# A change to a kernel

A Trainium2 kernel in raw Bass. Each change is traced through the code before it is run; then its result is given, and at the end why.

## The inputs

From the reference program:

~~~python
D_MODEL = 1024
BATCH = 1
SEQ = 256
DEPTH = 2
GRID_W = 64
CTX_LEN = 256
N_MIXERS = 3
ADA_CHUNKS = 6
NORM_EPS = 1e-6
CONV_KERNEL = 31
DA_HEAD_DIM = 64
DA_HEADS = D_MODEL // (2 * DA_HEAD_DIM)
DA_Q_BLOCK = 128
ROPE_THETA = 10000.0
ROPE_FREQS = DA_HEAD_DIM // 4
GDN_DK = 128
GDN_DV = 128
GDN_HEADS = D_MODEL // GDN_DK
GDN_SHORT_CONV = 5
GDN_CHUNK = 64
GDN_QK_W = GDN_HEADS * GDN_DK
GDN_V_W = GDN_HEADS * GDN_DV
GDN_CONV_CH = 2 * GDN_QK_W + GDN_V_W
GDN_IN_W = GDN_CONV_CH + GDN_V_W + 4 * GDN_HEADS
N_EXPERTS = 16
N_GROUPS = 4
GROUP_SIZE = N_EXPERTS // N_GROUPS
TOP_K = 2
D_EXPERT = 512
kernel_name = 'hybrid_conv_diffattn_gdn_moe_dit'
~~~

The reference program's inputs, by name, type and shape:

~~~text
x: float32 [1, 256, 1024]
c: float32 [1, 1024]
ctx: float32 [1, 256, 1024]
c_ctx: float32 [1024]
ada_w: float32 [2, 1024, 6144]
ada_b: float32 [2, 6144]
norm_mix_g: float32 [2, 1024]
norm_ffn_g: float32 [2, 1024]
final_norm_g: float32 [1024]
conv_pw1_w: float32 [1, 1024, 2048]
conv_pw1_b: float32 [1, 2048]
conv_dw_w: float32 [1, 31, 1024]
conv_dw_b: float32 [1, 1024]
conv_ln_g: float32 [1, 1024]
conv_ln_b: float32 [1, 1024]
conv_pw2_w: float32 [1, 1024, 1024]
conv_pw2_b: float32 [1, 1024]
diff_w_qkv: float32 [1, 1024, 3072]
diff_lambda: float32 [1, 4, 64]
diff_subln_g: float32 [1, 128]
diff_w_o: float32 [1, 1024, 1024]
gdn_w_in: float32 [0, 1024, 4128]
gdn_conv_w: float32 [0, 5, 3072]
gdn_a_log: float32 [0, 2, 8]
gdn_dt_bias: float32 [0, 2, 8]
gdn_norm_g: float32 [0, 128]
gdn_w_o: float32 [0, 1024, 1024]
router_w: float32 [1024, 16]
router_b: float32 [16]
moe_w_gate: float32 [2, 16, 1024, 512]
moe_w_up: float32 [2, 16, 1024, 512]
moe_w_down: float32 [2, 16, 512, 1024]
~~~

## The kernel

This version passes the check below. Parts that the changes do not touch are left out, as marked.

~~~python
from contextlib import ExitStack
import math
import numpy as np
import concourse.bass as bass
from concourse import mybir
F32 = mybir.dt.float32
I32 = mybir.dt.int32
U32 = mybir.dt.uint32
ALU = mybir.AluOpType
ACT = mybir.ActivationFunctionType
AX = mybir.AxisListType
P = 128
D = 1024
KC = D // P
SEQ, CTX = 256, 256
NTOK = SEQ + CTX
NT = NTOK // P
DEPTH = 2
ADA = 6
MODC = ADA * KC
TAPS = 31
PAD = TAPS // 2
UW = SEQ + 2 * PAD
HEADS = 8
HD = 64
E = 16
GROUPS = 4
GS = E // GROUPS
FE = 512
FC = FE // P
EPS = 1e-6
LAM_INIT = 0.8 - 0.6 * math.exp(-0.3 * 1)
SCALE = HD ** -0.5
GRID_W = 64
FREQS = HD // 4
THETA = 10000.0
OVER = 2 * NTOK // (P + 1)
PIECE = KC * FE
RING = 6
BIG = 1e30
QW = 32
QUADS = P // QW
C_ID, C_MEAN, C_HEAD, C_ONE, C_BEFORE, C_ROT = (P * k for k in range(6))
C_COS = 6 * P
C_SIN = C_COS + SEQ
C_EKEY = C_SIN + SEQ
C_GKEY = C_EKEY + NT * E
C_PASS = C_GKEY + NT * GROUPS
C_EXP = C_PASS + OVER * E
C_SEL = C_EXP + OVER * E
C_SELE = C_SEL + 2
C_END = C_SELE + E
STEPS = ("free", "turned", "rows", "gate_up", "silu", "act", "act_turned", "act_rows", "down", "out")
A_ADA, A_C, A_CC, A_PW1 = 0, DEPTH * MODC, DEPTH * MODC + KC, DEPTH * MODC + 2 * KC
B_MIX, B_FFN, B_FIN, B_DWB, B_LNG, B_LNB, B_PW2, B_SUB = 0, 16, 32, 40, 48, 56, 64, 72
B_ROWS = 73
TM = [P, P // 2]
MH = P // 2
ADA_PC = ADA * D // FE
REST = [("ada", 0, n) for n in range(4, ADA_PC)] + [("ada", 1, n) for n in range(ADA_PC)]
SEQ_A = ([(("ada", 0, 0), 4), (("ada", 0, 1), 5), (("ada", 0, 2), 0), (("ada", 0, 3), 1),
# ... lines 62 to 65 left out
SEQ_B = [(("qkv", 0, n), slot) for n, slot in zip((0, 2, 4, 1, 3, 5), (0, 1, 4, 5, 2, 3))] + [(("wo", 0, 0), 0), (("wo", 0, 1), 1)]
SETS = [((0, 1, 4), (5, 2, 3)), ((4, 5, 2), (3, 0, 1))]
FILL = [range(n, n + 2) for n in range(4, 12, 2)] + [range(n, n + 3) for n in range(12, 24, 3)]
UNITS = 2 * HEADS
PLAN = []
# ... lines 71 to 97 left out
def constants():
# ... lines 99 to 103 left out
    c[:, C_ONE:C_ONE + P] = 1.0
    c[:, C_BEFORE:C_BEFORE + P] = i[:, None] < i[None, :]
    half = (i // FREQS) % 2
    for m in range(P):
        if half[m]:
            c[m - FREQS, C_ROT + m] = 1.0
        else:
            c[m + FREQS, C_ROT + m] = -1.0
    axis, f = (i // (2 * FREQS)) % 2, i % FREQS
    tok = np.arange(SEQ)
    inv = (THETA ** (-np.arange(FREQS, dtype=np.float64) / FREQS)).astype(np.float32)
    pos = np.where(axis[:, None] == 0, tok[None, :] // GRID_W, tok[None, :] % GRID_W).astype(np.float32)
    ang = pos * inv[f][:, None]
    c[:, C_COS:C_COS + SEQ] = np.cos(ang)
    c[:, C_SIN:C_SIN + SEQ] = np.sin(ang)
    c[:, C_EKEY:C_EKEY + NT * E] = np.tile(E - np.arange(E), NT)
    c[:, C_GKEY:C_GKEY + NT * GROUPS] = np.tile(GROUPS - np.arange(GROUPS), NT)
    c[:, C_PASS:C_PASS + OVER * E] = np.repeat(np.arange(OVER), E)
    c[:, C_EXP:C_EXP + OVER * E] = np.tile(np.arange(E), OVER)
    for s in range(2):
        c[s::QW, C_SEL + s] = 1.0
    for e in range(E):
        c[e::QW, C_SELE + e] = 1.0
    return c
def build(nc, a, out):
    with ExitStack() as ctx:
        def sb(name, shape, dt=F32):
            return ctx.enter_context(nc.sbuf_tensor(name, shape, dt))
        def sem(name):
            return ctx.enter_context(nc.semaphore(name))
        ring = sb("ring", [P, RING, PIECE])
        X = sb("X", [P, KC, NTOK])
        H = sb("H", [P, KC, NTOK])
        UB = sb("UB", [P, KC * 2 * UW])
        V = sb("V", [P, KC * NTOK])
        W = sb("W", [P, NT * D])
        cst = sb("cst", [P, C_END])
        rowsA = sb("rowsA", [P, P])
        rowsB = sb("rowsB", [P, P])
        colA = sb("colA", [P, P])
        colB = sb("colB", [P, B_ROWS])
        cw = sb("cw", [P, KC, 32])
        rw = sb("rw", [P, KC, QW])
        rb = sb("rb", [P, E])
        sc = sb("sc", [P, KC, QW])
        mod = [sb(f"mod{l}", [P, MODC, 2]) for l in range(DEPTH)]
        modA = sb("modA", [P, 2, KC, 2])
        gb2 = sb("gb2", [P, KC, 2])
        R = sb("R", [P, NTOK])
# ... lines 153 to 163 left out
        oh = sb("oh", [P, 2, NT, E])
        pair = sb("pair", [P, 2, NT, E])
        g4 = sb("g4", [P, 10, NT * GROUPS])
        t1 = sb("t1", [P, 12, NT])
        wk = sb("wk", [P, 2, NT])
        slot = sb("slot", [P, 2 * NT], I32)
        ints = sb("ints", [P, 2, 24])
        offI = sb("offI", [P, 24], I32)
        numI = sb("numI", [P, E], I32)
        cum = sb("cum", [P, 2, 8 + E])
        ov = sb("ov", [P, 4, OVER * E])
        ovf = sb("ovf", [P, 2, 8])
        ovI = sb("ovI", [P, 3, 8], I32)
        novI = sb("novI", [P, 1], I32)
        zrow = sb("zrow", [P, D])
        ps = ctx.enter_context(nc.psum_tensor("ps", [P, 8, 512], F32))
        tap_rows = H[:, 0:2, :].rearrange("p j t -> p (j t)")
        U = UB[:, :].rearrange("p (j s w) -> p j s w", j=KC, s=2)
        Vt = V[:, :].rearrange("p (j t) -> p j t", j=KC)
# ... lines 183 to 190 left out
        Q = UB[:, 0:HEADS * SEQ].rearrange("p (h t) -> p h t", h=HEADS)
        pr = UB[:, HEADS * SEQ:HEADS * SEQ + 4 * NTOK].rearrange("p (b c t) -> p b c t", b=2, c=2)
        K = Vt
        O = Q
        OF = UB[:, 0:HEADS * SEQ]
        aT = [x.rearrange("p (k t) -> p k t", k=NT) for x in (sg[:, :, :].rearrange("p a b -> p (a b)"), zrow[:, :])]
        adaR = zrow[:, :].rearrange("p (b n) -> p b n", b=2)
        HR = H[:, 0:4, :].rearrange("p j t -> p (j t)")
        Hs = nc.dram_tensor("token_rows", (2 * NTOK + P, D), F32, kind="Internal").ap()
        Ys = nc.dram_tensor("expert_rows", (2 * NTOK + P, D), F32, kind="Internal").ap()
        def C(at, n=P):
            return cst[:, at:at + n]
        ident, mean, head_mean, ones, before, rot = (C(k) for k in (C_ID, C_MEAN, C_HEAD, C_ONE, C_BEFORE, C_ROT))
        w_in = [sem(f"w_in{s}") for s in range(RING + 1)]
        cst_in, vec_in, x_in, rw_in, lam_in = (sem(n) for n in ("cst_in", "vec_in", "x_in", "rw_in", "lam_in"))
        vecA_in = sem("vecA_in")
        vec_t, vec_c = sem("vec_t"), sem("vec_c")
        x_t, x_c = sem("x_t"), sem("x_c")
        c_silu = sem("c_silu")
# ... lines 210 to 222 left out
        fin_t, fin_c, out_w = sem("fin_t"), sem("fin_c"), sem("out_w")
        hs_pad = sem("hs_pad")
        lam_s, lam_e = sem("lam_s"), sem("lam_e")
        eps_r, root = sem("eps_r"), sem("root")
        ROOTS = {"mix0": 1, "ln": 2, "ffn0": 3, "mix1": 4, "heads": 5, "ffn1": 9, "fin": 10}
        n_sq, n_ms, n_hr, n_h = sem("n_sq"), sem("n_ms"), sem("n_hr"), sem("n_h")
        NORM = {k: i for i, k in enumerate(("mix0", "ffn0", "mix1", "ffn1", "fin"))}
        def chunk_done(eng, s, name, k):
            eng.wait_ge(s, NORM[name] * KC + k + 1)
        class Moe:
            def __init__(self, l):
                def s(k):
                    return sem(f"m{l}_{k}")
                self.route_p, self.route_c, self.route_t, self.score_r, self.pair_r, self.rank_p = (
                    s(k) for k in ("route_p", "route_c", "route_t", "score_r", "pair_r", "rank_p"))
                self.slot_r, self.over_r = s("slot_r"), s("over_r")
                self.rows_t, self.rows_c, self.scat = s("rows_t"), s("rows_c"), s("scat")
                self.h_in = [s("h_in0"), s("h_in1")]
                self.h_t, self.h_c = s("h_t"), s("h_c")
                self.gate_p, self.gate_s, self.act_r, self.down_p, self.y_c = (
                    [s(f"{k}{h}") for h in range(TM[l] // MH)] for k in ("gate_p", "gate_s", "act_r", "down_p", "y_c"))
                self.act_t, self.act_c = s("act_t"), s("act_c")
                self.y_out, self.y_free = s("y_out"), s("y_free")
                self.end = s("end")
                self.o_step, self.o_in, self.o_w, self.o_out = (s(k) for k in ("o_step", "o_in", "o_w", "o_out"))
                self.y_in = [s("y_in0"), s("y_in1")][0:l and 1 or 2]
                self.w1_r = s("w1_r")
                self.mix_r, self.mix_t, self.mix_x = (s(k) for k in ("mix_r", "mix_t", "mix_x"))
        moes = [Moe(l) for l in range(DEPTH)]
        VECS = 9
        TL = [NT, SEQ // P]
        T0 = [0, CTX // P]
        def piece_src(kind, l, n):
            cols = slice(n * FE, (n + 1) * FE)
            w = {"ada": a["ada_w"][l], "pw1": a["conv_pw1_w"][0], "pw2": a["conv_pw2_w"][0],
                 "qkv": a["diff_w_qkv"][0], "wo": a["diff_w_o"][0]}[kind]
            return w[:, cols].rearrange("(j p) n -> p j n", p=P)
        def slot_tile(slot):
            return W[:, :] if slot == RING else ring[:, slot, :]
        def piece(key):
            return slot_tile(PLACE[key][0]).rearrange("p (j n) -> p j n", j=KC)
        def landed(eng, key):
            eng.wait_ge(w_in[PLACE[key][0]], 16 * (PLACE[key][1] + 1))
# ... lines 266 to 280 left out
        def expert_landed(eng, l, b, k, i):
            slot, n, _ = PLACE[("moe", l, b, k)]
            eng.wait_ge(w_in[slot], i * 16 + 16 * (n + 1))
        def gate_out(h):
            return ps[0:MH, h, :]
        def up_out(h):
            return ps[MH:P, h, :]
        def acts(x, h):
            return x[h * MH:(h + 1) * MH, :]
        def down_out(h):
            return ps[:, 3 + h, :]
        def y_part(b, h):
            return yrow[:, b, h * 512:(h + 1) * 512]
        def write_rows(pool, b, h, r, s):
            for c in range(2):
                pool.dma_start(Ys[bass.ds(r + h * MH, MH), c * 512:(c + 1) * 512],
                               y_part(b, h)[c * MH:(c + 1) * MH, :]).then_inc(s, 16)
        def with_half(eng, h, e, run, skip):
            if h == 0:
                run()
                return
            n = eng.value_load(numI[0:1, bass.ds(e, 1)], min_val=0, max_val=2 * NTOK)
            with eng.If(n > MH):
                run()
            with eng.Else():
                skip()
        def step_done(eng, m, j, step):
            eng.wait_ge(m.o_step, j * len(STEPS) + (STEPS.index(step) + 1))
        def rotated(r):
            is_k, g = divmod(r % 8, 4)
            h = 4 * (r // 8) + g
            return K[:, h, CTX:NTOK] if is_k else Q[:, h, :]
        def gate_tile(s):
            return ring[:, s, :].rearrange("p (j n) -> p j n", j=KC)
        def down_tile(s):
            return ring[:, s, :].rearrange("p (j n) -> p j n", j=FC)
        block = ctx.enter_context(nc.Block())
        @block.sync
        def _(sp):
            def free(key):
                if PLACE[key][2] is not None:
                    sems, n = last_read[PLACE[key][2]]
                    for s in sems if isinstance(sems, list) else [sems]:
                        sp.wait_ge(s, n)
            def load(key):
                free(key)
                if PLACE[key][0] == RING and PLACE[key][1] == 0:
                    sp.wait_ge(x_t, KC)
                kind, l, m = key
                sp.dma_start(piece(key), piece_src(kind, l, m)).then_inc(w_in[PLACE[key][0]], 16)
            def expert_srcs(l, e):
                return [a["moe_w_gate"][l].rearrange("e (p j) n -> e p (j n)", j=KC)[e],
                        a["moe_w_up"][l].rearrange("e (p j) n -> e p (j n)", j=KC)[e],
                        a["moe_w_down"][l].rearrange("e (p j) n -> e p (j n)", j=FC)[e]]
            def experts(l):
                m = moes[l]
                for b in range(2):
                    for k, src in enumerate(expert_srcs(l, b)):
                        free(("moe", l, b, k))
                        slot = SETS[l][b][k]
                        sp.dma_start(ring[:, slot, :], src).then_inc(w_in[slot], 16)
                M = TM[l]
                sp.wait_ge(m.slot_r, 1)
                for b in range(2):
                    r = sp.value_load(offI[0:1, b:b + 1], min_val=0, max_val=2 * NTOK)
                    sp.wait_ge(m.scat, 32 * TL[l])
                    sp.wait_ge(hs_pad, 32)
                    sp.dma_start(hrow[0:M, b, :], Hs[bass.ds(r, M), :]).then_inc(m.h_in[b], 16)
                r = sp.value_load(offI[0:1, 2:3], min_val=0, max_val=2 * NTOK)
                sp.wait_ge(m.h_t, 2)
                sp.dma_start(hrow[0:M, 0, :], Hs[bass.ds(r, M), :]).then_inc(m.h_in[0], 16)
                with sp.Fori(0, E // 2 - 1) as i:
                    for b in range(2):
                        for k, src in enumerate(expert_srcs(l, i * 2 + (2 + b))):
                            if k == 0:
                                for s in m.gate_p:
                                    sp.wait_ge(s, i * 2 + (b + 1))
                            elif k == 2:
                                r = sp.value_load(offI[0:1, bass.ds(i * 2 + (b + 3), 1)], min_val=0, max_val=2 * NTOK)
                                sp.wait_ge(m.scat, 32 * TL[l])
                                sp.wait_ge(m.h_t, i * 4 + (2 * b + 4))
                                sp.dma_start(hrow[0:M, 1 - b, :], Hs[bass.ds(r, M), :]).then_inc(m.h_in[1 - b], 16)
                                for s in m.down_p:
                                    sp.wait_ge(s, i * 2 + (b + 1))
                            slot = SETS[l][b][k]
                            sp.dma_start(ring[:, slot, :], src).then_inc(w_in[slot], 16)
                sp.wait_ge(m.h_in[0], 16 * (E // 2 + 1))
                sp.wait_ge(m.over_r, 1)
                n_over = sp.value_load(novI[0:1, 0:1], min_val=0, max_val=OVER)
                with sp.If(n_over > 0):
                    with sp.Fori(0, n_over) as j:
                        e = sp.value_load(ovI[0:1, 0, bass.ds(j, 1)], min_val=0, max_val=E - 1)
                        step_done(sp, m, j, "free")
                        for k, src in enumerate(expert_srcs(l, e)):
                            sp.dma_start(ring[:, SETS[l][0][k], :], src).then_inc(m.o_w, 16)
                    sp.wait_ge(m.end, 1)
                with sp.Else():
                    sp.nop()
# ... lines 379 to 392 left out
            for t in range(2):
                sp.dma_start(out[0, t * P:(t + 1) * P, :], Wt[:, t, :]).then_inc(out_w, 16)
            sp.wait_ge(out_w, 32)
        @block.gpsimd
        def _(pool):
            pool.memset(UB[:, :], 0.0).then_inc(pad_z, 1)
            pool.wait_ge(ada_t, DEPTH * ADA_PC)
            pool.memset(zrow[:, :], 0.0).then_inc(pad_z, 1)
            pool.wait_ge(pad_z, 2)
            for rows in (Hs, Ys):
                pool.dma_start(rows[2 * NTOK:2 * NTOK + P, :], zrow[:, :]).then_inc(hs_pad, 16)
            def experts(l):
                m = moes[l]
                T, M, NH = TL[l], TM[l], TM[l] // MH
                pool.wait_ge(m.slot_r, 1)
                for t in range(T):
                    pool.wait_ge(m.rows_c, 2 * (t + 1))
                    for k in range(2):
                        pool.indirect_dma_start(
                            Hs[:, :], bass.IndirectOffsetOnAxis(ap=slot[:, k * NT + t:k * NT + t + 1].bitcast(U32), axis=0),
                            Wt[:, t, :], None).then_inc(m.scat, 16)
                if l == 0:
                    pool.wait_ge(hs_pad, 32)
                for b in range(2):
                    pool.nop().then_inc(m.y_free, 1)
                def write(b, i):
                    e = i * 2 + b
                    r = pool.value_load(offI[0:1, bass.ds(e, 1)], min_val=0, max_val=2 * NTOK)
                    for h in range(NH):
                        def rows():
                            pool.wait_ge(m.y_c[h], e + 2)
                            write_rows(pool, b, h, r, m.y_out)
                            pool.wait_ge(m.y_out, e * 32 * NH + 32 * (h + 1))
                        def none():
                            for c in range(2):
                                pool.dma_start(Ys[2 * NTOK + P - 1:2 * NTOK + P, c * QW:(c + 1) * QW],
                                               zrow[0:1, c * QW:(c + 1) * QW]).then_inc(m.y_out, 16)
                            pool.wait_ge(m.y_out, e * 32 * NH + 32 * (h + 1))
                        with_half(pool, h, e, rows, none)
                    pool.nop().then_inc(m.y_free, 1)
                with pool.Fori(0, E // 2 - 1) as i:
                    for b in range(2):
                        write(b, i)
                for b in range(2):
                    write(b, E // 2 - 1)
                pool.wait_ge(m.over_r, 1)
                n_over = pool.value_load(novI[0:1, 0:1], min_val=0, max_val=OVER)
                with pool.If(n_over > 0):
                    with pool.Fori(0, n_over) as j:
                        r = pool.value_load(ovI[0:1, 1, bass.ds(j, 1)], min_val=0, max_val=2 * NTOK)
                        step_done(pool, m, j, "free")
                        pool.wait_ge(m.h_in[0], 16 * (E // 2 + 1))
                        pool.wait_ge(m.scat, 32 * T)
                        pool.dma_start(hrow[0:M, 0, :], Hs[bass.ds(r, M), :]).then_inc(m.o_in, 16)
                        step_done(pool, m, j, "out")
                        r = pool.value_load(ovI[0:1, 2, bass.ds(j, 1)], min_val=0, max_val=2 * NTOK)
                        for h in range(NH):
                            write_rows(pool, 0, h, r, m.o_out)
                        pool.wait_ge(m.o_out, j * 32 * NH + 32 * NH)
                with pool.Else():
                    pool.nop()
                pool.wait_ge(m.end, 1)
                for t in range(T):
                    for k, dst in enumerate((Wt, Ht)):
                        pool.indirect_dma_start(
                            dst[:, t, :], None, Ys[:, :],
                            bass.IndirectOffsetOnAxis(ap=slot[:, k * NT + t:k * NT + t + 1].bitcast(U32), axis=0)
                        ).then_inc(m.y_in[t // 2], 16)
            for l in range(DEPTH):
                experts(l)
        @block.tensor
        def _(pe):
            def turn(out, in_, n=P):
                return pe.transpose(out, in_, ident[0:n, 0:n])
            def ada_rows(g):
                key = ("ada", g // ADA_PC, g % ADA_PC)
                landed(pe, key)
                if g >= 2:
                    pe.wait_ge(ada_r, g - 1)
                for r in range(KC // QUADS):
                    for q in range(QUADS):
                        k = r * QUADS + q
                        mm = pe.matmul(ps[q * QW:(q + 1) * QW, g % 2, :], sc[:, k, :], piece(key)[:, k, :],
                                       start=(r == 0), stop=(r == KC // QUADS - 1))
                mm.then_inc(ada_p, 1)
            def ada_turn(g):
                pe.wait_ge(ada_r, g + 1)
                if g >= 1:
                    pe.wait_ge(ada_c, g)
                for q in range(FC):
                    mm = pe.matmul(ps[:, 7, 2 * q:2 * q + 2], adaR[:, g % 2, q * P:(q + 1) * P], C(C_SEL, 2),
                                   start=True, stop=True)
                mm.then_inc(ada_t, 1)
            def norm(name, sq, c0, bank):
                for k in range(KC):
                    chunk_done(pe, n_sq, name, k)
                    mm = pe.matmul(ps[:, bank, c0:NTOK], mean, sq[:, k, c0:NTOK], start=(k == 0), stop=(k == KC - 1))
                mm.then_inc(n_ms, 1)
            def experts(l):
# ... lines 492 to 521 left out
                def rows_turned(b, s):
                    hv = hrow[:, b, :].rearrange("p (n j) -> p j n", j=KC)
                    for k in range(KC):
                        mm = turn(ps[:, 5 + k // 4, (k % 4) * P:(k % 4 + 1) * P], hv[:, k, :])
                        if s is m.h_t and k == 3:
                            mm.then_inc(s, 1)
                    mm.then_inc(s, 1)
                tiles = [[gate_tile(SETS[l][b][0]), gate_tile(SETS[l][b][1]), down_tile(SETS[l][b][2])] for b in range(2)]
                def product_in(b, h):
                    for k in range(KC):
                        for dst, w in ((gate_out(h), tiles[b][0]), (up_out(h), tiles[b][1])):
                            mm = pe.matmul(dst, hT[:, b, k * P + h * MH:k * P + (h + 1) * MH], w[:, k, :],
                                           start=(k == 0), stop=(k == KC - 1))
                    return mm
                def act_turned(s):
                    av = ea.rearrange("p (n j) -> p j n", j=FC)
                    for k in range(FC):
                        mm = turn(ps[:, 2, k * P:(k + 1) * P], av[:, k, :])
                    mm.then_inc(s, 1)
                def product_down(b, h):
                    for k in range(FC):
                        for c in range(2):
                            mm = pe.matmul(down_out(h)[c * MH:(c + 1) * MH, :], eaT[:, k * P + h * MH:k * P + (h + 1) * MH],
                                           tiles[b][2][:, k, c * 512:(c + 1) * 512], start=(k == 0), stop=(k == FC - 1))
                    return mm
                def rows(b, i):
                    pe.wait_ge(m.h_in[b], i * 16 + 16)
                    rows_turned(b, m.h_t)
                def gate_up(b, i, first=False):
# ... lines 551 to 554 left out
                    for h in range(NH):
                        def run():
                            if not first:
                                pe.wait_ge(m.act_r[h], e)
                            product_in(b, h).then_inc(m.gate_p[h], 1)
                        def skip():
                            pe.wait_ge(m.gate_p[0], e + 1)
                            pe.nop().then_inc(m.gate_p[h], 1)
                        with_half(pe, h, e, run, skip)
                def turned(b, i):
                    for s in m.act_r:
                        pe.wait_ge(s, i * 2 + (b + 1))
                    act_turned(m.act_t)
                def down(b, i):
                    e = i * 2 + b
                    expert_landed(pe, l, b, 2, i)
                    pe.wait_ge(m.act_c, e + 1)
                    for h in range(NH):
                        def run():
                            pe.wait_ge(m.y_c[h], e + 1)
                            product_down(b, h).then_inc(m.down_p[h], 1)
                        def skip():
                            pe.wait_ge(m.down_p[0], e + 1)
                            pe.nop().then_inc(m.down_p[h], 1)
                        with_half(pe, h, e, run, skip)
                pe.wait_ge(m.over_r, 1)
                pe.wait_ge(m.rows_c, 2 * T)
                rows(0, 0)
# ... lines 583 to 598 left out
                down(1, last)
                pe.wait_ge(m.over_r, 1)
                n_over = pe.value_load(novI[0:1, 0:1], min_val=0, max_val=OVER)
                for s in m.y_c:
                    pe.wait_ge(s, E + 1)
                pe.wait_ge(m.y_free, E + 2)
                pe.nop().then_inc(m.o_step, 1)
                with pe.If(n_over > 0):
                    with pe.Fori(0, n_over) as j:
# ... lines 608 to 620 left out
                        step_done(pe, m, j, "out")
                        pe.wait_ge(m.o_out, j * 32 * NH + 32 * NH)
                        pe.nop().then_inc(m.o_step, 1)
                with pe.Else():
                    pe.nop()
                pe.nop().then_inc(m.end, 1)
                for g in range(KC * T // 2):
                    st, k = g // KC + t0 // 2, g % KC
# ... lines 629 to 720 left out
            def rotate(r):
                i = 12 * (r // 8) + r % 8
                pe.wait_ge(prod_c, i + 1)
                if r >= 1:
                    pe.wait_ge(rot_r, r)
                pe.matmul(ps[:, 7, 0:SEQ], rot, rotated(r), start=True, stop=True).then_inc(rot_p, 1)
            def scores(u):
                h, qt = divmod(u, 2)
                if u % 8 == 0:
                    pe.wait_ge(rot_r, u + 8)
                if u >= 2:
                    pe.wait_ge(s_e, 2 * (u - 1))
                for c in range(2):
                    pe.matmul(ps[:, 2 * (u % 2) + c, :], Q[c * HD:(c + 1) * HD, h, qt * P:(qt + 1) * P],
                              K[c * HD:(c + 1) * HD, h, :], start=True, stop=True).then_inc(s_p, 1)
            def weights(u):
                pe.wait_ge(s_a, u + 1)
                if u >= 1:
                    pe.wait_ge(a_c, u)
                for k in range(NT):
                    mm = turn(ps[:, 4, k * P:(k + 1) * P], pr[:, u % 2, 0, k * P:(k + 1) * P])
                mm.then_inc(a_t, 1)
            def values(h):
                pe.wait_ge(a_c, 2 * (h + 1))
                if h % 4 == 0:
                    pe.wait_ge(prod_c, 12 * (h // 4 + 1))
                if h >= 1:
                    pe.wait_ge(o_c, h)
                for k in range(NT):
                    mm = pe.matmul(ps[:, 5, 0:SEQ], Wt[:, k, h * P:(h + 1) * P], aT[h % 2][:, k, :],
                                   start=(k == 0), stop=(k == NT - 1))
                mm.then_inc(o_p, 1)
# ... lines 753 to 780 left out
        def _(act):
            def rows(dst, src, n):
                act.dma_start(dst, src.rearrange("(r p) -> r p", p=P) if n > 1 else src).then_inc(
                    vecA_in if dst.tensor.name == rowsA.name else vec_in, 16)
            flat = {k: a[k] for k in ("ada_b", "norm_mix_g", "norm_ffn_g", "conv_pw1_b", "conv_dw_b", "conv_ln_g",
# ... lines 786 to 807 left out
            def ada_rows_copy(g):
                act.wait_ge(ada_p, g + 1)
                if g >= 2:
                    act.wait_ge(ada_t, g - 1)
                act.copy(adaR[:, g % 2, :], ps[:, g % 2, :]).then_inc(ada_r, 1)
            def ada_copy(g):
                l, n = divmod(g, ADA_PC)
                act.wait_ge(ada_t, g + 1)
                act.copy(mod[l][:, 4 * n:4 * n + 4, :].rearrange("p a b -> p (a b)"), ps[:, 7, 0:8]).then_inc(ada_c, 1)
            def squares(c0, ready):
                for k in range(KC):
                    act.wait_ge(*ready(k))
                    act.activation(Vt[:, k, c0:NTOK], X[:, k, c0:NTOK], ACT.Square).then_inc(n_sq, 1)
            def take_root(name, bank, c0):
                if name == "ln":
                    act.wait_ge(var_p, 1)
                else:
                    act.wait_ge(n_ms, NORM[name] + 1)
                act.activation(R[:, c0:NTOK], ps[:, bank, c0:NTOK], ACT.Sqrt, bias=epsc[:, 0:1]).then_inc(root, 1)
            def modulate(name, l, which, c0):
                for k in range(KC):
                    chunk_done(act, n_hr, name, k)
                    for st in range(c0 // CTX, 2):
                        v = H[:, k, st * CTX:(st + 1) * CTX]
                        i = act.activation(v, v, ACT.Identity, bias=mod[l][:, (3 * which) * KC + k, st:st + 1],
                                           scale=modA[:, which, k, st:st + 1])
                    i.then_inc(n_h, 1)
            def experts(l):
                m = moes[l]
                T, NH = TL[l], TM[l] // MH
                act.wait_ge(m.route_p, 1)
                act.copy(R[:, T0[l] * P:NTOK], ps[:, 3, T0[l] * P:NTOK]).then_inc(m.route_c, 1)
                for g in range(2 * T):
                    if g == 2:
                        act.wait_ge(m.route_t, 1)
                        act.activation(score[:, 0:T, :].rearrange("p t e -> p (t e)"), ps[:, 2, 0:T * E],
                                       ACT.Sigmoid).then_inc(m.score_r, 1)
                    act.wait_ge(m.rows_t, g + 1)
                    act.copy(Wt[:, g // 2, (g % 2) * 512:(g % 2 + 1) * 512], ps[:, 4 + g % 4, :]).then_inc(m.rows_c, 1)
                def silu(e, first=False):
                    for h in range(NH):
                        def run():
                            act.wait_ge(m.gate_p[h], e + 1)
                            if not first:
                                act.wait_ge(m.act_r[h], e)
                            act.activation(acts(eg, h), gate_out(h), ACT.Silu).then_inc(m.gate_s[h], 1)
                        def skip():
                            act.wait_ge(m.gate_s[0], e + 1)
                            act.nop().then_inc(m.gate_s[h], 1)
                        with_half(act, h, e, run, skip)
                def output(b, i):
                    act.wait_ge(m.down_p[0], i * 2 + (b + 1))
                    act.wait_ge(m.y_free, i * 2 + (b + 1))
                    act.copy(y_part(b, 0), down_out(0)).then_inc(m.y_c[0], 1)
                act.nop().then_inc(m.y_c[0], 1)
                silu(0, first=True)
                with act.Fori(0, E // 2 - 1) as i:
                    silu(i * 2 + 1)
                    output(0, i)
                    silu(i * 2 + 2)
                    output(1, i)
                last = E // 2 - 1
                silu(E - 1)
                output(0, last)
                output(1, last)
                act.wait_ge(m.over_r, 1)
                n_over = act.value_load(novI[0:1, 0:1], min_val=0, max_val=OVER)
                with act.If(n_over > 0):
                    with act.Fori(0, n_over) as j:
                        step_done(act, m, j, "gate_up")
                        for h in range(NH):
                            i = act.activation(acts(eg, h), gate_out(h), ACT.Silu)
                        i.then_inc(m.o_step, 1)
                with act.Else():
                    act.nop()
                for t in range(T):
                    act.wait_ge(m.y_in[t // 2], 64)
                    act.mul(Wt[:, t, :], Wt[:, t, :], wk[:, 0, t:t + 1]).then_inc(m.w1_r, 1)
# ... lines 886 to 938 left out
            def product_copy(i):
                n, r = divmod(i, 12)
                q, g = divmod(r, 4)
                bank = (6, 5)[i % 2] if n == 0 else 6
                act.wait_ge(prod_p, i + 1)
                if q == 0:
                    c = act.copy(Q[:, 4 * n + g, :], ps[:, bank, CTX:NTOK])
                elif q == 1:
                    c = act.copy(K[:, 4 * n + g, :], ps[:, bank, :])
                else:
                    c = act.copy(Wt[:, g, n * 512:(n + 1) * 512], ps[:, bank, :])
                c.then_inc(prod_c, 1)
            def exponentials(u):
                b = u % 2
                for c in range(2):
                    act.wait_ge(s_m, 2 * u + c + 1)
                    if u >= 2:
                        act.wait_ge(a_t, u - 1)
                    act.activation(pr[:, b, c, :], ps[:, 2 * b + c, :], ACT.Exp, bias=sm[:, b, c, 0:1], scale=SCALE,
                                   accum_out=sm[:, b, c, 1:2]).then_inc(s_e, 1)
            def turned_copy(u):
                h, qt = divmod(u, 2)
                act.wait_ge(a_t, u + 1)
                if u >= 4:
                    act.wait_ge(o_p, h - 1)
                act.copy(aT[h % 2][:, :, qt * P:(qt + 1) * P],
                         ps[:, 4, :].rearrange("p (k t) -> p k t", k=NT)).then_inc(a_c, 1)
# ... lines 966 to 985 left out
        def _(v):
            count = [0]
            def link(i):
                count[0] += 1
                i.then_inc(dve, 1)
                v.wait_ge(dve, count[0])
            def bc(ap, shape):
                return ap.to_broadcast(shape)
            def rstd(name, c0):
                v.wait_ge(root, ROOTS[name])
                link(v.reciprocal(R[:, c0:NTOK], R[:, c0:NTOK]))
            def norm(name, c0):
                rstd(name, c0)
                for k in range(KC):
                    v.tensor_tensor(H[:, k, c0:NTOK], X[:, k, c0:NTOK], R[:, c0:NTOK], ALU.mult).then_inc(n_hr, 1)
            def bias_mods(l, a0, a1):
                link(v.tensor_tensor(mod[l][:, a0:a1, :], mod[l][:, a0:a1, :],
                                     colA[:, A_ADA + l * MODC + a0:A_ADA + l * MODC + a1].unsqueeze(2).to_broadcast([P, a1 - a0, 2]), ALU.add))
            def gain(l, which):
                at = (B_FFN if which else B_MIX) + l * KC
                return v.scalar_tensor_tensor(modA[:, which, :, :], mod[l][:, (3 * which + 1) * KC:(3 * which + 2) * KC, :],
                                              1.0, colB[:, at:at + KC].unsqueeze(2).to_broadcast([P, KC, 2]), ALU.add, ALU.mult)
            def experts(l):
# ... lines 1009 to 1011 left out
                def te(x):
                    return x[:, 0:T, :]
                def per_tok(x):
                    return x.unsqueeze(2).to_broadcast([P, T, E])
                def tok(n):
                    return t1[:, n, 0:T]
# ... lines 1018 to 1024 left out
                def q(n):
                    return g4[:, n, 0:G4]
# ... lines 1027 to 1035 left out
                def tg(n):
                    return q(n).rearrange("p (t g) -> p t g", t=T)
                def tok_g(n):
                    return tok(n).unsqueeze(2).to_broadcast([P, T, GROUPS])
# ... lines 1040 to 1062 left out
                def sums(q):
                    return ps[:, 2, q * T * E:(q + 1) * T * E].rearrange("p (t e) -> p t e", t=T)
# ... lines 1065 to 1074 left out
                link(v.tensor_tensor(te(tB), te(tB), sums(2), ALU.add))
                mine = ov[:, :, :].rearrange("p a b -> p (a b)")[:, 0:2 * T * E].rearrange("p (k t e) -> p k t e", k=2, t=T)
                for k in range(2):
                    i = v.tensor_tensor(mine[:, k], te(tB), oh[:, k, 0:T, :], ALU.mult)
                link(i)
                for k in range(2):
                    i = v.tensor_reduce(tok(8 + k), mine[:, k], AX.X, ALU.add)
                link(i)
                v.tensor_copy(slot[:, 0:T], tok(8))
                v.tensor_copy(slot[:, NT:NT + T], tok(9))
                v.tensor_copy(offI[:, :], ints[:, 0, :]).then_inc(m.slot_r, 1)
                for k in range(2):
                    link(v.tensor_tensor(te(sel), te(score), oh[:, k, 0:T, :], ALU.mult))
                    link(v.tensor_reduce(tok(4 + k), te(sel), AX.X, ALU.add))
                link(v.tensor_tensor(tok(6), tok(4), tok(5), ALU.add))
                link(v.reciprocal(tok(7), tok(6)))
                for k in range(2):
                    link(v.tensor_tensor(wk[:, k, 0:T], tok(4 + k), tok(7), ALU.mult))
                link(v.memset(cum[:, :, :], 0.0))
                link(v.tensor_scalar(tA[:, 0, :], num, float(M), None, ALU.is_gt))
                for k in range(2, T * P // M):
                    link(v.scalar_tensor_tensor(tA[:, 0, :], num, float(k * M), tA[:, 0, :], ALU.is_gt, ALU.add))
                link(v.tensor_copy(cum[:, 0, 8:8 + E], tA[:, 0, :]))
                src = 0
                for step in (1, 2, 4, 8):
                    link(v.tensor_tensor(cum[:, 1 - src, 8:8 + E], cum[:, src, 8:8 + E],
                                         cum[:, src, 8 - step:8 + E - step], ALU.add))
                    src = 1 - src
                up_to = cum[:, src, 8:8 + E]
                link(v.tensor_copy(novI[:, :], cum[:, src, 8 + E - 1:8 + E]))
                def oe(n):
                    return ov[:, n, :].rearrange("p (i e) -> p i e", e=E)
                def over_e(x):
                    return x.unsqueeze(1).to_broadcast([P, OVER, E])
# ... lines 1109 to 1112 left out
                link(v.tensor_tensor(oe(1), expert, ovf[:, 0, 0:OVER].unsqueeze(2).to_broadcast([P, OVER, E]), ALU.is_equal))
                link(v.tensor_tensor(tB[:, 0, :], up_to, tA[:, 0, :], ALU.subtract))
                link(v.tensor_tensor(oe(2), passes, over_e(tB[:, 0, :]), ALU.subtract))
                link(v.tensor_scalar(oe(2), oe(2), 1.0, float(M), ALU.add, ALU.mult))
# ... lines 1117 to 1122 left out
                for k in range(3):
                    link(v.tensor_copy(ovI[:, k, 0:OVER], ovf[:, min(k, 1), 0:OVER]))
                v.nop().then_inc(m.over_r, 1)
                def cols(ap, n):
                    return ap.rearrange("p (k t) -> p k t", k=n)[:, :, 0:M]
                def rows_copy(b, h):
                    return v.tensor_copy(cols(hT[:, b, h * 512:(h + 1) * 512], 4), cols(ps[:, 5 + h, :], 4))
                def rows(b, i):
                    for h in range(2):
                        v.wait_ge(m.h_t, i * 4 + (2 * b + h + 1))
                        c = rows_copy(b, h)
                    c.then_inc(m.h_c, 1)
                def turned(b, i):
                    v.wait_ge(m.act_t, i * 2 + (b + 1))
                    v.tensor_copy(cols(eaT, FC), cols(ps[:, 2, :], FC)).then_inc(m.act_c, 1)
                def gated(b, i):
                    e = i * 2 + b
                    for h in range(NH):
                        def run():
                            v.wait_ge(m.gate_s[h], e + 1)
                            v.tensor_tensor(acts(ea, h), acts(eg, h), up_out(h), ALU.mult).then_inc(m.act_r[h], 1)
                        def skip():
                            v.wait_ge(m.act_r[0], e + 1)
                            v.nop().then_inc(m.act_r[h], 1)
                        with_half(v, h, e, run, skip)
                def output(b, i):
                    e = i * 2 + b
                    for h in range(1, NH):
                        def run():
                            v.wait_ge(m.down_p[h], e + 1)
                            v.wait_ge(m.y_free, e + 1)
                            v.tensor_copy(y_part(b, h), down_out(h)).then_inc(m.y_c[h], 1)
                        def skip():
                            v.wait_ge(m.y_c[h], e + 1)
                            v.nop().then_inc(m.y_c[h], 1)
                        with_half(v, h, e, run, skip)
                for h in range(1, NH):
                    v.nop().then_inc(m.y_c[h], 1)
                rows(0, 0)
                rows(1, 0)
# ... lines 1163 to 1253 left out
            for k in range(KC):
                v.tensor_tensor(Vt[:, k, :], Vt[:, k, :], ps[:, 2, :], ALU.subtract).then_inc(cen, 1)
            rstd("ln", 0)
            v.wait_ge(cen, KC)
# ... lines 1258 to 1271 left out
            for k in range(2):
                link(v.tensor_tensor(lam[:, 2 * k, :], lam[:, 2 * k, :], lam[:, 2 * k + 1, :], ALU.mult))
                link(v.tensor_reduce(lamt[:, k:k + 1], lam[:, 2 * k, :], AX.X, ALU.add))
            v.nop().then_inc(lam_s, 1)
            link(v.tensor_scalar(subg[:, :], colB[:, B_SUB:B_SUB + 1], 1.0 - LAM_INIT, None, ALU.mult))
            cos, sin = cst[:, C_COS:C_COS + SEQ], cst[:, C_SIN:C_SIN + SEQ]
            def rotary(r):
                t = rotated(r)
                part = R[:, (r % 2) * SEQ:(r % 2 + 1) * SEQ]
                if r >= 2:
                    v.wait_ge(rot_r, r - 1)
                v.wait_ge(rot_p, r + 1)
                v.tensor_tensor(part, ps[:, 7, 0:SEQ], sin, ALU.mult)
                link(v.tensor_tensor(t, t, cos, ALU.mult))
                v.tensor_tensor(t, t, part, ALU.add).then_inc(rot_r, 1)
# ... lines 1287 to 1289 left out
            def maxima(u):
                b = u % 2
                for c in range(2):
                    v.wait_ge(s_p, 2 * u + c + 1)
                    if u >= 2:
                        v.wait_ge(s_e, 2 * (u - 2) + c + 1)
                    link(v.tensor_reduce(sm[:, b, c, 2:3], ps[:, 2 * b + c, :], AX.X, ALU.max))
                    v.tensor_scalar(sm[:, b, c, 0:1], sm[:, b, c, 2:3], -SCALE, None, ALU.mult).then_inc(s_m, 1)
            def combine(u):
                b = u % 2
                v.wait_ge(s_e, 2 * u + 2)
                link(v.reciprocal(sm[:, b, :, 3], sm[:, b, :, 1]))
                link(v.tensor_tensor(sm[:, b, 1, 3:4], sm[:, b, 1, 3:4], lamt[:, 5:6], ALU.mult))
                link(v.tensor_scalar(pr[:, b, 0, :], pr[:, b, 0, :], sm[:, b, 0, 3:4], None, ALU.mult))
                v.scalar_tensor_tensor(pr[:, b, 0, :], pr[:, b, 1, :], sm[:, b, 1, 3:4], pr[:, b, 0, :],
                                       ALU.mult, ALU.add).then_inc(s_a, 1)
            def out_copy(h):
                v.wait_ge(o_p, h + 1)
                v.tensor_copy(O[:, h, :], ps[:, 5, 0:SEQ]).then_inc(o_c, 1)
# ... lines 1309 to 1332 left out
_INS = ["x", "c", "ctx", "c_ctx", "ada_w", "ada_b", "norm_mix_g", "norm_ffn_g", "final_norm_g",
# ... lines 1334 to 1336 left out
def kernel(**inputs):
# ... lines 1338 to 1345 left out
    for name, arr in given.items():
        arrays[f"in_{name}"] = arr
        aps[name] = nc.dram_tensor(f"in_{name}", arr.shape, _mybir.dt.from_np(arr.dtype), kind="ExternalInput").ap()
    out = nc.dram_tensor("out_0", (1, SEQ, D), F32, kind="ExternalOutput").ap()
# ... lines 1350 to 1353 left out
~~~

## The check

Each version is built for the chip and then run in the instruction-level simulator with its race detector on. The run must end, and the outputs must be finite and agree with the reference within bounds. A version can fail by a data race, a semaphore race, a deadlock, NaN or inf, wrong values, a read of memory that it has not written, or a refusal by the build. The simulator fills memory that was never written with NaN and refuses most reads of bytes that still belong to an earlier tile.

## Change 1, to the kernel above

~~~diff
--- before.py
+++ after.py
@@ -49,7 +49,9 @@
 C_EXP = C_PASS + OVER * E
 C_SEL = C_EXP + OVER * E
 C_SELE = C_SEL + 2
-C_END = C_SELE + E
+C_WROW = C_SELE + E
+C_WPAD = C_WROW + 4
+C_END = C_WPAD + 2 * E
 STEPS = ("free", "turned", "rows", "gate_up", "silu", "act", "act_turned", "act_rows", "down", "out")
 A_ADA, A_C, A_CC, A_PW1 = 0, DEPTH * MODC, DEPTH * MODC + KC, DEPTH * MODC + 2 * KC
 B_MIX, B_FFN, B_FIN, B_DWB, B_LNG, B_LNB, B_PW2, B_SUB = 0, 16, 32, 40, 48, 56, 64, 72
@@ -124,6 +126,11 @@
         c[s::QW, C_SEL + s] = 1.0
     for e in range(E):
         c[e::QW, C_SELE + e] = 1.0
+    for h in range(2):
+        for e in range(E):
+            c[:, C_WPAD + h * E + e] = 4 * NTOK + (2 * (e % 2) + h) * P + i
+        c[:, C_WROW + 2 * h] = h * MH + i % MH
+        c[:, C_WROW + 2 * h + 1] = 2 * (h * MH + i % MH) + i // MH
     return c
 def build(nc, a, out):
     with ExitStack() as ctx:
@@ -170,6 +177,8 @@
         ints = sb("ints", [P, 2, 24])
         offI = sb("offI", [P, 24], I32)
         numI = sb("numI", [P, E], I32)
+        wrow = sb("wrow", [P, E, 2], I32)
+        wcur = sb("wcur", [P, 2, 2], I32)
         cum = sb("cum", [P, 2, 8 + E])
         ov = sb("ov", [P, 4, OVER * E])
         ovf = sb("ovf", [P, 2, 8])
@@ -197,7 +206,7 @@
         adaR = zrow[:, :].rearrange("p (b n) -> p b n", b=2)
         HR = H[:, 0:4, :].rearrange("p j t -> p (j t)")
         Hs = nc.dram_tensor("token_rows", (2 * NTOK + P, D), F32, kind="Internal").ap()
-        Ys = nc.dram_tensor("expert_rows", (2 * NTOK + P, D), F32, kind="Internal").ap()
+        Ys = nc.dram_tensor("expert_rows", (2 * NTOK + 2 * P + 2, D), F32, kind="Internal").ap()
         def C(at, n=P):
             return cst[:, at:at + n]
         ident, mean, head_mean, ones, before, rot = (C(k) for k in (C_ID, C_MEAN, C_HEAD, C_ONE, C_BEFORE, C_ROT))
@@ -242,7 +251,8 @@
                 self.gate_p, self.gate_s, self.act_r, self.down_p, self.y_c = (
                     [s(f"{k}{h}") for h in range(TM[l] // MH)] for k in ("gate_p", "gate_s", "act_r", "down_p", "y_c"))
                 self.act_t, self.act_c = s("act_t"), s("act_c")
-                self.y_out, self.y_free = s("y_out"), s("y_free")
+                self.y_out, self.y_free = [s("y_out0"), s("y_out1")], s("y_free")
+                self.w_cur, self.w_now = s("w_cur"), s("w_now")
                 self.end = s("end")
                 self.o_step, self.o_in, self.o_w, self.o_out = (s(k) for k in ("o_step", "o_in", "o_w", "o_out"))
                 self.y_in = [s("y_in0"), s("y_in1")][0:l and 1 or 2]
@@ -344,7 +354,7 @@
                 for b in range(2):
                     r = sp.value_load(offI[0:1, b:b + 1], min_val=0, max_val=2 * NTOK)
                     sp.wait_ge(m.scat, 32 * TL[l])
-                    sp.wait_ge(hs_pad, 32)
+                    sp.wait_ge(hs_pad, 16)
                     sp.dma_start(hrow[0:M, b, :], Hs[bass.ds(r, M), :]).then_inc(m.h_in[b], 16)
                 r = sp.value_load(offI[0:1, 2:3], min_val=0, max_val=2 * NTOK)
                 sp.wait_ge(m.h_t, 2)
@@ -399,8 +409,7 @@
             pool.wait_ge(ada_t, DEPTH * ADA_PC)
             pool.memset(zrow[:, :], 0.0).then_inc(pad_z, 1)
             pool.wait_ge(pad_z, 2)
-            for rows in (Hs, Ys):
-                pool.dma_start(rows[2 * NTOK:2 * NTOK + P, :], zrow[:, :]).then_inc(hs_pad, 16)
+            pool.dma_start(Hs[2 * NTOK:2 * NTOK + P, :], zrow[:, :]).then_inc(hs_pad, 16)
             def experts(l):
                 m = moes[l]
                 T, M, NH = TL[l], TM[l], TM[l] // MH
@@ -412,30 +421,39 @@
                             Hs[:, :], bass.IndirectOffsetOnAxis(ap=slot[:, k * NT + t:k * NT + t + 1].bitcast(U32), axis=0),
                             Wt[:, t, :], None).then_inc(m.scat, 16)
                 if l == 0:
-                    pool.wait_ge(hs_pad, 32)
+                    pool.wait_ge(hs_pad, 16)
                 for b in range(2):
                     pool.nop().then_inc(m.y_free, 1)
+                pool.wait_ge(m.over_r, 1)
+                Yhalf = Ys[:, :].rearrange("r (c n) -> (r c) n", c=2)
                 def write(b, i):
                     e = i * 2 + b
-                    r = pool.value_load(offI[0:1, bass.ds(e, 1)], min_val=0, max_val=2 * NTOK)
-                    for h in range(NH):
-                        def rows():
-                            pool.wait_ge(m.y_c[h], e + 2)
-                            write_rows(pool, b, h, r, m.y_out)
-                            pool.wait_ge(m.y_out, e * 32 * NH + 32 * (h + 1))
-                        def none():
-                            for c in range(2):
-                                pool.dma_start(Ys[2 * NTOK + P - 1:2 * NTOK + P, c * QW:(c + 1) * QW],
-                                               zrow[0:1, c * QW:(c + 1) * QW]).then_inc(m.y_out, 16)
-                            pool.wait_ge(m.y_out, e * 32 * NH + 32 * (h + 1))
-                        with_half(pool, h, e, rows, none)
+                    def half(h):
+                        pool.indirect_dma_start(Yhalf, bass.IndirectOffsetOnAxis(ap=wcur[:, b, h:h + 1].bitcast(U32), axis=0),
+                                                y_part(b, h), None).then_inc(m.y_out[b], 16)
+                    pool.tensor_copy(wcur[:, b, :], wrow[:, bass.ds(e, 1), :].rearrange("p a h -> p (a h)")).then_inc(m.w_cur, 1)
+                    for s in m.y_c:
+                        pool.wait_ge(s, e + 2)
+                    pool.wait_ge(m.w_cur, e + 1)
+                    pool.nop().then_inc(m.w_now, 1)
+                    half(0)
+                    if NH == 2:
+                        n = pool.value_load(numI[0:1, bass.ds(e, 1)], min_val=0, max_val=2 * NTOK)
+                        with pool.If(n > MH):
+                            half(1)
+                        with pool.Else():
+                            pool.dma_start(Ys[2 * NTOK + 2 * P + b:2 * NTOK + 2 * P + b + 1, 0:QW], zrow[0:1, 0:QW]).then_inc(m.y_out[b], 16)
+                def written(b, i):
+                    pool.wait_ge(m.y_out[b], i * 16 * NH + 16 * NH)
                     pool.nop().then_inc(m.y_free, 1)
+                write(0, 0)
                 with pool.Fori(0, E // 2 - 1) as i:
                     for b in range(2):
-                        write(b, i)
+                        write(1 - b, i + b)
+                        written(b, i)
+                write(1, E // 2 - 1)
                 for b in range(2):
-                    write(b, E // 2 - 1)
-                pool.wait_ge(m.over_r, 1)
+                    written(b, E // 2 - 1)
                 n_over = pool.value_load(novI[0:1, 0:1], min_val=0, max_val=OVER)
                 with pool.If(n_over > 0):
                     with pool.Fori(0, n_over) as j:
@@ -455,7 +473,7 @@
                 for t in range(T):
                     for k, dst in enumerate((Wt, Ht)):
                         pool.indirect_dma_start(
-                            dst[:, t, :], None, Ys[:, :],
+                            dst[:, t, :], None, Ys[0:2 * NTOK, :],
                             bass.IndirectOffsetOnAxis(ap=slot[:, k * NT + t:k * NT + t + 1].bitcast(U32), axis=0)
                         ).then_inc(m.y_in[t // 2], 16)
             for l in range(DEPTH):
@@ -1090,6 +1108,18 @@
                 link(v.reciprocal(tok(7), tok(6)))
                 for k in range(2):
                     link(v.tensor_tensor(wk[:, k, 0:T], tok(4 + k), tok(7), ALU.mult))
+                place = ov[:, :, :].rearrange("p a b -> p (a b)")
+                mine, at = place[:, 0:2 * E], place[:, 2 * E:4 * E]
+                for h in range(NH):
+                    v.tensor_scalar(mine[:, h * E:(h + 1) * E], num, C(C_WROW + 2 * h, 1), None, ALU.is_gt)
+                    i = v.tensor_scalar(at[:, h * E:(h + 1) * E], off, 2.0, C(C_WROW + 2 * h + 1, 1), ALU.mult, ALU.add)
+                link(i)
+                link(v.tensor_tensor(at[:, 0:NH * E], at[:, 0:NH * E], C(C_WPAD, NH * E), ALU.subtract))
+                link(v.tensor_tensor(at[:, 0:NH * E], at[:, 0:NH * E], mine[:, 0:NH * E], ALU.mult))
+                link(v.tensor_tensor(at[:, 0:NH * E], at[:, 0:NH * E], C(C_WPAD, NH * E), ALU.add))
+                for h in range(NH):
+                    i = v.tensor_copy(wrow[:, :, h], at[:, h * E:(h + 1) * E])
+                link(i)
                 link(v.memset(cum[:, :, :], 0.0))
                 link(v.tensor_scalar(tA[:, 0, :], num, float(M), None, ALU.is_gt))
                 for k in range(2, T * P // M):
~~~

### Trace

1. The hunks in order.
   - Constants: `C_WROW` (4 columns) and `C_WPAD` (2*E = 32 columns) are appended to `cst`, and `constants()` fills them.
   - New SBUF: `wrow` [P,16,2] I32 and `wcur` [P,2,2] I32.
   - `Ys` grows to 2*NTOK + 2*P + 2 rows.
   - `y_out` becomes two semaphores; `w_cur` and `w_now` are new.
   - `sp` waits `hs_pad` for 16. The pool pads only `Hs` and also waits for 16.
   - Pool `write` is split into an indirect scatter (`write`) and a wait (`written`). The loop is pipelined by one expert, and the `over_r` wait moves ahead of it.
   - The gather source becomes `Ys[0:2 * NTOK, :]`.
   - Vector computes `wrow` in the scratch `ov` before `memset(cum)`.

2. Scatter addresses. `write_rows` put partitions c*64..c*64+63 of `y_part(b, h)` into row r + h*64 + t, column half c. In `Yhalf` that is half-row 2*(r + h*64 + t) + c.
   - `C_WROW + 2 * h + 1` holds 2*(h*64 + i%64) + i//64, and Vector adds `off * 2`.
   - For partition 70, h=1, off=100: t=6, c=1, wanted 2*(100+64+6)+1 = 341. Computed: 200 + 2*(64+6) + 1 = 341.
   - The mask `num > h*64 + i%64` keeps exactly the expert's own rows; num=1 keeps t=0 in both column halves.

3. Could the pads collide or leave the tensor?
   - The pad is 2048 + (2*(e%2)+h)*128 + i. The highest is 2048 + 3*128 + 127 = 2559, which is row 1279.
   - `Ys` has 1282 rows. The skip DMA uses rows 1280 + b, so the last is 1281, inside the tensor.
   - Within one DMA each partition has its own pad, and valid targets are distinct. The Trainium skill's DMA page requires unique indices in one scatter, and these are unique.
   - Experts e and e+1 in flight have different parity, and h=0 and h=1 differ as well.

4. Arithmetic: (at - pad)*mine + pad. All values are integers below 4096, exact in fp32 and exact on the I32 copy. The operands are [P,16] and [P,32] with [P,1] fp32 scalars from `cst`, one of them beside an immediate 2.0, which is legal on Vector. `place` needs 4*E = 64 of 448 columns of `ov`.

5. Vector ordering. Earlier readers of `ov` (the `tensor_reduce` pair) are closed by `link(i)`. The four new `tensor_scalar` writes touch disjoint columns, and a link follows the last. This is the same Vector queue, which the Trainium skill's TensorE page calls strict FIFO. The next three steps are linked, and both `wrow` copies precede a link. `oe(...)` reuses `ov` only after that. `off` and `num` are defined in left-out lines of `experts`; `num` is already used as a [P,E] operand, but `off` cannot be seen here.

6. Does the pool read `wrow` before it is written? `pool.wait_ge(m.over_r, 1)` precedes the first `tensor_copy`, and `over_r` is raised by Vector after the linked copies. Nothing printed makes Vector wait for the pool before `over_r`; the scatters into `Hs` are issued before this wait, so `sp` gets `scat`. No cycle is found.

7. `wcur` reuse. The order is write e=0; then i=0: write e=1, written(0,0), write e=2, written(1,0). For i=3: write e=7, written(0,3), write e=8, written(1,3). For i=6: write 13, written(0,6), write 14, written(1,6). Then write 15, written(0,7), written(1,7).
   - The copy for e=2 overwrites `wcur[:, 0, :]` after `y_out[0]` reached 32, so both index reads for e=0 are over.
   - Descriptor cores reading other cores' partitions are covered by `wait_ge(m.w_cur, e + 1)`, with copies in e order and one increment each. This is the wait the GPSIMD page asks for.

8. `y_out` counts, NH=2: each expert adds 16 for `half(0)` and 16 for either `half(1)` or the skip DMA. `written(b, i)` waits i*32+32: 32, 128 at i=3, 256 at i=7. The next expert on the same b is issued only after this wait, so no later increment can fill the count. With NH=1 the waits are 16 to 128, with one DMA each.

9. Does holding back `y_free` stall the producers?
   - `y_free` starts at 2. Output e=1 needs 2, so `y_c` reaches 3 and write e=1 proceeds. `written(0,0)` then gives 3, which output e=2 needs.
   - Generally write(e+1) needs only `y_free` e+2, already given. The total is 18 = E+2, as PE requires. PE's `down` waits `y_c[h] >= e+1`, which is the previous output.
   - The skipping half still raises `y_c[1]` through Vector's `skip`, so the wait on both entries is met.

10. `yrow` hazards. `half(h)` reads all 128 partitions of 512 columns. Scalar writes half 0 and Vector half 1, and `product_down` fills both 64-partition parts. Overwrites need `y_free >= e+1`, hence a completed DMA of expert e-2. If half 1 is skipped, it is not read.

11. DRAM overlap. Previously M-row windows overlapped between neighbours; now the targets are disjoint, so two experts in flight name different bytes. Could the checker treat an indirect target as the whole tensor? The kernel already issues up to eight `Hs` scatters with no wait between them, beside an `Hs` pad write that those scatters do not wait for, and it passes. Actual addresses are disjoint here, so no collision arises. Overflow writes start only after `y_free` 18, as before, and still win over the ordinary rows.

12. Unwritten reads. `Ys` pads are no longer zeroed, but the gather is limited to rows 0..1023. Layer 0 has 1024 assignments, so every row is covered by an expert's first 128 rows or by the overflow passes. Layer 1 reads its own slots. The `hs_pad` total is now 16, matching both printed waits. `zrow` is still zero for the skip DMA in layer 0; the later `aT` alias comes after layer 0 ends.

13. Build side. `wrow[:, bass.ds(e, 1), :]` is a register-offset SBUF operand of a pool copy, [P,2] into [P,2], I32, with no PSUM, and it steps along the free dimension only. `Yhalf` starts at offset 0 with 512-element rows, matching [128,512]. `i + b` and `e` are affine like the existing expressions. Semaphores grow by six, with about 80 in the two layers. SBUF grows by 288 bytes per partition; the total cannot be formed because lines 153 to 163 are left out. `w_now` has no waiter and only the pool's own `nop` raises it, so it cannot race.

14. Weighing. No fault was found. The riskiest new access is the overwrite of `wcur` and `yrow` while an indirect DMA reads them, closed by `pool.wait_ge(m.y_out[b], i * 16 * NH + 16 * NH)`. Residual risk lies in the unseen `off`, the SBUF total and the register-offset pool copy. The forecast is a pass.

Verdict before the run: it passes the check (chance of passing: 82 in 100).

### Result

The version passed the check.

## Why change 1 passed

A near version failed with a data race:

~~~text
RaceCondition: Single-core race (core 0)
WRITE(expert_rows) without proper synchronization with prior op WRITE(expert_rows) that updates m0_y_out0 to 32, but this WRITE only waited on m0_y_out0 >= 0. Both are SDMA packets (numbered per (queue, engine) ring, over the whole run, in the order their producers registered them): prior is packet #11 on SWDGE queue 0 (qPoolDynamic) engine 7; current is packet #12 on SWDGE queue 0 (qPoolDynamic) engine 7: same ring (engine 7), but no packet from #11 up to (not including) #12 carries DMB or WB, and a bit on the later packet itself orders nothing before it. Remedy: DMB or WB on the earlier pack [cut]
[cut]
~~~

From that version to this one (the hunks that bear on the fault; 4 others are left out):

~~~diff
--- before.py
+++ after.py
@@ -52,5 +52,5 @@
 C_WROW = C_SELE + E
 C_WPAD = C_WROW + 4
-C_END = C_WPAD + 1
+C_END = C_WPAD + 2 * E
 STEPS = ("free", "turned", "rows", "gate_up", "silu", "act", "act_turned", "act_rows", "down", "out")
 A_ADA, A_C, A_CC, A_PW1 = 0, DEPTH * MODC, DEPTH * MODC + KC, DEPTH * MODC + 2 * KC
@@ -127,8 +127,9 @@
     for e in range(E):
         c[e::QW, C_SELE + e] = 1.0
-    c[:, C_WPAD] = 4 * NTOK + i
     for h in range(2):
+        for e in range(E):
+            c[:, C_WPAD + h * E + e] = 4 * NTOK + (2 * (e % 2) + h) * P + i
         c[:, C_WROW + 2 * h] = h * MH + i % MH
-        c[:, C_WROW + 2 * h + 1] = 2 * (h * MH + i % MH) + i // MH - c[:, C_WPAD]
+        c[:, C_WROW + 2 * h + 1] = 2 * (h * MH + i % MH) + i // MH
     return c
 def build(nc, a, out):
@@ -206,5 +207,5 @@
         HR = H[:, 0:4, :].rearrange("p j t -> p (j t)")
         Hs = nc.dram_tensor("token_rows", (2 * NTOK + P, D), F32, kind="Internal").ap()
-        Ys = nc.dram_tensor("expert_rows", (2 * NTOK + P, D), F32, kind="Internal").ap()
+        Ys = nc.dram_tensor("expert_rows", (2 * NTOK + 2 * P + 2, D), F32, kind="Internal").ap()
         def C(at, n=P):
             return cst[:, at:at + n]
@@ -443,5 +443,5 @@
                             half(1)
                         with pool.Else():
-                            pool.dma_start(Ys[2 * NTOK + P - 1:2 * NTOK + P, 0:QW], zrow[0:1, 0:QW]).then_inc(m.y_out[b], 16)
+                            pool.dma_start(Ys[2 * NTOK + 2 * P + b:2 * NTOK + 2 * P + b + 1, 0:QW], zrow[0:1, 0:QW]).then_inc(m.y_out[b], 16)
                 def written(b, i):
                     pool.wait_ge(m.y_out[b], i * 16 * NH + 16 * NH)
@@ -1115,6 +1115,7 @@
                     i = v.tensor_scalar(at[:, h * E:(h + 1) * E], off, 2.0, C(C_WROW + 2 * h + 1, 1), ALU.mult, ALU.add)
                 link(i)
+                link(v.tensor_tensor(at[:, 0:NH * E], at[:, 0:NH * E], C(C_WPAD, NH * E), ALU.subtract))
                 link(v.tensor_tensor(at[:, 0:NH * E], at[:, 0:NH * E], mine[:, 0:NH * E], ALU.mult))
-                link(v.tensor_scalar(at[:, 0:NH * E], at[:, 0:NH * E], C(C_WPAD, 1), None, ALU.add))
+                link(v.tensor_tensor(at[:, 0:NH * E], at[:, 0:NH * E], C(C_WPAD, NH * E), ALU.add))
                 for h in range(NH):
                     i = v.tensor_copy(wrow[:, :, h], at[:, h * E:(h + 1) * E])
~~~

The risk sits in the pipelining: `write(1 - b, i + b)` issues expert e+1's scatter before `written(b, i)` waits for expert e. Masked partitions still write, so their targets must differ between experts in flight. `c[:, C_WPAD + h * E + e] = 4 * NTOK + (2 * (e % 2) + h) * P + i` gives each parity and half its own 128 half-rows, up to 2559, inside 1282 rows; skips use row 1280 or 1281.

The near version had `c[:, C_WPAD] = 4 * NTOK + i` for all. Its message names two writes of `expert_rows`: the prior raises `m0_y_out0` to 32, so it is expert 0's second write, and the current waited only for 0. As packet #12 directly follows #11 on engine 7, the likely pair is `half(1)` of expert 0 and `half(0)` of expert 1, meeting on pad half-rows. The near version's single skip row had the same exposure between neighbouring experts; which pair fired is not printed. The deciding rule is in the message and the Trainium skill's DMA page: writes through one engine are not ordered by being on the same ring. Later use of the same parity is held by `pool.wait_ge(m.y_out[b], i * 16 * NH + 16 * NH)`. Pad bytes are never gathered, so the overlap itself would likely not alter results; not run.

On a chip. No chip run of this version is shown, and a pass in the simulator leaves that open.

The trace in hindsight. The forecast was right. Step 3 decided it, naming the parity, the halves and skip rows 1280 and 1281; steps 7 and 8 closed reuse.

Step 11 is false where it says the `Hs` scatters go out "with no wait between them": `pool.wait_ge(m.rows_c, 2 * (t + 1))` stands between the pairs, though no wait on `scat` does.

Recounted and right: 2559 and row 1279, 64 of 448 columns, 32/128/256, `y_free` 18, six added semaphores and 80 in the two layers' `Moe` objects, 288 bytes.

Steps 11 and 12 rest on left-out lines for where the overflow windows lie; step 5 for `off`. The pass settles, for the simulator and these inputs, `off`, the space total, the register-offset copy and the disjoint-address doubt.

To carry over. When a scatter masks rows by sending them to dummy addresses and more than one such DMA is in flight, check that the dummy and placeholder targets also differ between all writes that no completion wait separates.
